# A change to a kernel

A Trainium2 kernel in Tile. Each change is traced through the code before it is run; then its result is given, and at the end why.

## The inputs

From the reference program:

~~~python
D_MODEL = 2048
BATCH = 1
SEQ = 256
DEPTH = 1
MEM_LEN = 256
EPS = 1e-6
NEG_INF = -1e30
D_FF = 5632
MIX_WIDTH = D_MODEL
GLA_WIDTH = MIX_WIDTH // 2
MOBA_WIDTH = MIX_WIDTH - GLA_WIDTH
GLA_HEADS = 4
GLA_DV = GLA_WIDTH // GLA_HEADS
GLA_DK = GLA_DV // 2
GLA_QK = GLA_HEADS * GLA_DK
GLA_GATE_RANK = 16
GLA_GATE_TAU = 16.0
GLA_CHUNK = 64
MOBA_DH = 128
MOBA_HEADS = MOBA_WIDTH // MOBA_DH
MOBA_BLOCK = 256
MOBA_TOPK = 3
MOBA_QCHUNK = 32
XATTN_HEADS = 4
XATTN_DH = 128
XATTN_WIDTH = XATTN_HEADS * XATTN_DH
IN_SPLITS = (GLA_QK, GLA_QK, GLA_WIDTH, GLA_WIDTH, GLA_GATE_RANK, MOBA_WIDTH, MOBA_WIDTH, MOBA_WIDTH)
W_IN_COLS = sum(IN_SPLITS)
kernel_name = "hymba_gla_moba_macaron_layer"
_drawn_inputs = setup_inputs
def setup_inputs(seed: int = 0) -> dict:
    key = jax.random.key(seed)
    ks = jax.random.split(key, 32)
    L = DEPTH
    def w(k, shape, fan_in):
        return jax.random.normal(k, shape, jnp.float32) * (fan_in ** -0.5)
    def gain(k, shape):
        return 1.0 + 0.05 * jax.random.normal(k, shape, jnp.float32)
    return {
        "x": jax.random.normal(ks[0], (BATCH, SEQ, D_MODEL), jnp.float32),
        "mem": jax.random.normal(ks[1], (BATCH, MEM_LEN, D_MODEL), jnp.float32),
        "ffn1_norm": gain(ks[2], (L, D_MODEL)),
        "ffn1_w_gate": w(ks[3], (L, D_MODEL, D_FF), D_MODEL),
        "ffn1_w_up": w(ks[4], (L, D_MODEL, D_FF), D_MODEL),
        "ffn1_w_down": w(ks[5], (L, D_FF, D_MODEL), D_FF),
        "mix_norm": gain(ks[6], (L, D_MODEL)),
        "w_in": w(ks[7], (L, D_MODEL, W_IN_COLS), D_MODEL),
        "gla_w_gate2": w(ks[8], (L, GLA_GATE_RANK, GLA_QK), GLA_GATE_RANK),
        "gla_b_gate2": 0.1 * jax.random.normal(ks[9], (L, GLA_QK), jnp.float32),
        "gla_out_norm": gain(ks[10], (L, GLA_DV)),
        "moba_q_norm": gain(ks[11], (L, MOBA_DH)),
        "moba_k_norm": gain(ks[12], (L, MOBA_DH)),
        "w_out": w(ks[13], (L, MIX_WIDTH, D_MODEL), MIX_WIDTH),
        "xattn_norm": gain(ks[14], (L, D_MODEL)),
        "mem_norm": gain(ks[15], (L, D_MODEL)),
        "xattn_w_q": w(ks[16], (L, D_MODEL, XATTN_WIDTH), D_MODEL),
        "xattn_w_kv": w(ks[17], (L, D_MODEL, 2 * XATTN_WIDTH), D_MODEL),
        "xattn_w_o": w(ks[18], (L, XATTN_WIDTH, D_MODEL), XATTN_WIDTH),
        "xattn_q_norm": gain(ks[19], (L, XATTN_DH)),
        "xattn_k_norm": gain(ks[20], (L, XATTN_DH)),
        "ffn2_norm": gain(ks[21], (L, D_MODEL)),
        "ffn2_w_gate": w(ks[22], (L, D_MODEL, D_FF), D_MODEL),
        "ffn2_w_up": w(ks[23], (L, D_MODEL, D_FF), D_MODEL),
        "ffn2_w_down": w(ks[24], (L, D_FF, D_MODEL), D_FF),
    }
def setup_inputs(seed=0):
    import zlib
    import numpy as np
    out = dict(_drawn_inputs(seed))
    spreads = {}
    factors = {'gla_b_gate2': 3.53,
     'gla_out_norm': 2.865,
     'moba_q_norm': 8.0,
     'moba_k_norm': 8.0,
     'xattn_norm': 8.0,
     'mem_norm': 8.0,
     'xattn_q_norm': 8.0,
     'xattn_k_norm': 8.0,
     'ffn2_norm': 3.029}
    for name, (base, spread) in spreads.items():
        noise = np.random.default_rng([zlib.crc32(name.encode()), seed]).standard_normal(out[name].shape)
        drawn = base * np.exp(spread * noise) if base else spread * noise
        out[name] = __import__('jax').numpy.asarray(drawn.astype(out[name].dtype))
    for name, factor in factors.items():
        out[name] = (out[name] * factor).astype(out[name].dtype)
    return out
~~~

## The kernel

This version passes the check below.

~~~python
import collections
from contextlib import ExitStack, contextmanager
import concourse.bass as bass
import concourse.tile as tile
from concourse import mybir
from concourse.masks import make_identity
from concourse._compat import with_exitstack
F32 = mybir.dt.float32
F32R = mybir.dt.float32r
BF16 = mybir.dt.bfloat16
AF = mybir.ActivationFunctionType
ALU = mybir.AluOpType
AX = mybir.AxisListType
PSUM = bass.MemoryType.PSUM
P = 128
D = 2048
T = 256
M = 256
NT = T // P
KC = D // P
DFF = 5632
NB = 512
EPS = 1e-6
NEG = -1e30
GH = 4
GDK = 128
GDV = 256
GQK = GH * GDK
GW = GH * GDV
RANK = 16
TAU = 16.0
CH = 64
NCH = T // CH
BH = 8
DH = 128
XH = 4
XW = XH * DH
OFF_Q, OFF_K, OFF_V, OFF_R = 0, GQK, 2 * GQK, 2 * GQK + GW
OFF_LR = OFF_R + GW
OFF_MQ = OFF_LR + RANK
OFF_MK = OFF_MQ + BH * DH
OFF_MV = OFF_MK + BH * DH
RAWS = 3
HIS = 6
T2K = 7
KINDS = "NSNSNSNN"
@with_exitstack
def hymba_layer(ctx: ExitStack, tc: tile.TileContext, x, mem, ffn1_norm, ffn1_w_gate, ffn1_w_up,
                ffn1_w_down, mix_norm, w_in, gla_w_gate2, gla_b_gate2, gla_out_norm, moba_q_norm,
                moba_k_norm, w_out, xattn_norm, mem_norm, xattn_w_q, xattn_w_kv, xattn_w_o,
                xattn_q_norm, xattn_k_norm, ffn2_norm, ffn2_w_gate, ffn2_w_up, ffn2_w_down, out):
    nc = tc.nc
    x, mem, out = x[0], mem[0], out[0]
    w1g, w1u, w1d = ffn1_w_gate[0], ffn1_w_up[0], ffn1_w_down[0]
    w2g, w2u, w2d = ffn2_w_gate[0], ffn2_w_up[0], ffn2_w_down[0]
    w_in, w_out = w_in[0], w_out[0]
    w_q, w_kv, w_o = xattn_w_q[0], xattn_w_kv[0], xattn_w_o[0]
    const = ctx.enter_context(tc.tile_pool(name="const", bufs=1))
    wp = ctx.enter_context(tc.tile_pool(name="wp", bufs=RAWS))
    act = ctx.enter_context(tc.tile_pool(name="act", bufs=1))
    small = ctx.enter_context(tc.tile_pool(name="small", bufs=2))
    pools = {}
    @contextmanager
    def phase(name, n_mm):
        with tc.tile_pool(name=f"mm{name}", bufs=n_mm, space=PSUM) as mm, \
                tc.tile_pool(name=f"aux{name}", bufs=8 - n_mm, space=PSUM) as aux, \
                tc.tile_pool(name=f"tmp{name}", bufs=2) as tmp, \
                tc.tile_pool(name=f"own{name}", bufs=1) as own:
            pools.update(mm=mm, aux=aux, tmp=tmp, own=own)
            yield
    count = [0]
    def nm(s):
        count[0] += 1
        return f"{s}_{count[0]}"
    x_sb = act.tile([P, NT, D], F32, tag="x", name="x_sb")
    norms = [ffn1_norm, mix_norm, xattn_norm, mem_norm, ffn2_norm]
    G1, GMIX, GX, GMEM, G2 = range(5)
    graw = const.tile([P, P], F32, name="graw")
    nc.sync.dma_start(graw[:KC, :], ffn1_norm.rearrange("o (c p) -> (o c) p", p=P))
    for t in range(NT):
        nc.sync.dma_start(x_sb[:, t, :NB], x[t * P:(t + 1) * P, :NB])
    warm = small.tile([P, 48], F32, tag="warm", name="warm", bufs=1)[:, :1]
    nc.vector.memset(warm, 0.0)
    nc.scalar.activation(warm, warm, AF.Silu)
    ident = const.tile([P, P], F32, name="ident")
    make_identity(nc, ident)
    gT1 = const.tile([P, 32], F32, name="gT1")[:, :KC]
    gT2 = const.tile([P, 96], F32, name="gT2")[:, :4 * KC + 4]
    gT = [gT1] + [gT2[:, i * KC:(i + 1) * KC] for i in range(4)]
    g_mq, g_mk, g_xq, g_xk = (gT2[:, 4 * KC + i:4 * KC + i + 1] for i in range(4))
    def turn_gains(src, dst, ps):
        n = src.shape[0]
        nc.tensor.transpose(ps[:, :n], src, ident[:n, :n])
        nc.scalar.activation(dst, ps[:, :n], AF.Copy)
    def aux_tile(shape):
        n = 1
        for s in shape[1:]:
            n *= s
        t = pools["aux"].tile([P, NB], F32, tag="aux", name=nm("aux"))[:, :n]
        if len(shape) == 3:
            t = t.rearrange("p (a b) -> p a b", a=shape[1])
        return t
    def act_tile(shape, tag, dtype=F32):
        return act.tile(shape, dtype, tag=tag, name=nm(tag))
    def own_tile(shape, tag, dtype=F32):
        return pools["own"].tile(shape, dtype, tag=tag, name=nm(tag))
    def tmp_tile(shape, tag, bufs=2, dtype=F32):
        return pools["tmp"].tile(shape, dtype, tag=tag, name=nm(tag), bufs=bufs)
    def half_kb(shape=(P, NB)):
        return tmp_tile(list(shape), "t2k", 8 if "mix" in pools else T2K)
    ahead = {}
    def raw_tile():
        return wp.tile([P, 4, NB], F32, tag="raw", name=nm("raw"))
    def load_raw(k0, c0, w, n=NB, step=4):
        raw = raw_tile()[:, :step, :n]
        nc.sync.dma_start(raw, w[k0 * P:(k0 + step) * P, c0:c0 + n].rearrange("(k p) n -> p k n", p=P))
        return raw
    def take_raw(k0, c0, w, n=NB, step=4):
        key = id(w), k0, c0
        return ahead.pop(key) if key in ahead else load_raw(k0, c0, w, n, step)
    def load_pair(k0, c0, wg, wu):
        raw = raw_tile()
        for dst, w in ((raw[:, 1:3, :], wg), (raw[:, 0:4:3, :], wu)):
            nc.sync.dma_start(dst, w[k0 * P:(k0 + 2) * P, c0:c0 + NB].rearrange("(k p) n -> p k n", p=P))
        return raw
    def split_to(hi, lo, src):
        nc.scalar.activation(hi, src, AF.Copy)
        nc.vector.tensor_tensor(lo, src, hi.bitcast(F32), op=ALU.subtract)
    def split_raw(raw):
        k, n = raw.shape[1:]
        bufs = 3 if "mix" in pools else HIS
        hi, lo = (tmp_tile([P, 2, NB], tag, bufs, F32R)[:, :k, :n] for tag in ("whi", "wlo"))
        split_to(hi, lo, raw)
        return [(hi[:, i, :], lo[:, i, :]) for i in range(k)]
    def mm3(p, a, w, start, stop):
        nc.tensor.matmul(p, a[0], w[0], start=start, stop=False)
        nc.tensor.matmul(p, a[0], w[1], start=False, stop=False)
        nc.tensor.matmul(p, a[1], w[0], start=False, stop=stop)
    def bank(n=NB):
        return pools["mm"].tile([P, NB], F32, tag="mm", name=nm("mm"))[:, :n]
    class Block:
        def __init__(self, a, w, c0, nk, done, w_k0=0, n=NB):
            self.a, self.w, self.c0, self.nk, self.w_k0, self.n = a, w, c0, nk, w_k0, n
            self.done = done
            self.ps = [bank(n) for _ in range(NT)]
        def step(self, k0, nk=4):
            hi, lo = self.a
            k2 = k0
            while k2 < k0 + nk:
                raw = take_raw(self.w_k0 + k2, self.c0, self.w, self.n, min(4, k0 + nk - k2))
                for i in range(0, raw.shape[1], 2):
                    ws = split_raw(raw[:, i:i + 2])
                    for t in range(NT):
                        s = slice(t * P, (t + 1) * P)
                        for k, w in enumerate(ws, k2 + i):
                            mm3(self.ps[t], (hi[:, k, s], lo[:, k, s]), w, k == 0,
                                k == self.nk - 1)
                k2 += raw.shape[1]
            pump()
            if k0 + nk == self.nk:
                self.done(self.ps)
    class Pair:
        def __init__(self, a, wg, wu, c0):
            self.a, self.wg, self.wu, self.c0 = a, wg, wu, c0
            self.p = {n: bank() for n in ("p1", "r6", "r7", "p2", "r5", "r3", "q4")}
            self.left = {n: KINDS.count("S") + (0 if n in ("p1", "r6", "r7") else 1) *
                         KINDS.count("N") for n in self.p}
            self.total = dict(self.left)
        def add(self, name, a, w, last):
            first = self.total[name] == self.left[name] and name not in self.begun
            self.begun.add(name)
            mm3(self.p[name], a, w, first, last and self.left[name] == 1)
            if last:
                self.left[name] -= 1
        begun = None
        def step(self, q):
            if self.begun is None:
                self.begun = set()
            a = self.a
            raw = load_pair(2 * q, self.c0, self.wg, self.wu)
            g, u2 = raw[:, 1:3], raw[:, 3:4]
            if KINDS[q] == "N":
                gs, us = split_raw(g), split_raw(raw[:, 0:4:3])
                for name, t, ws in (("p2", 0, gs), ("q4", 1, gs), ("r3", None, us), ("r5", 1, us)):
                    for i, w in enumerate(ws):
                        x = a.diff(2 * q + i) if t is None else a.plain(t, 2 * q + i)
                        self.add(name, x, w, i == 1)
            else:
                sa, sb = (tmp_tile([P, 2, NB], "st") for _ in range(2))
                nc.vector.tensor_tensor(sa, raw[:, 1:4:2], raw[:, 0:1].to_broadcast([P, 2, NB]),
                                        op=ALU.add)
                nc.vector.tensor_tensor(sb[:, 0:1], sa[:, 0:1], u2, op=ALU.add)
                nc.vector.tensor_tensor(sb[:, 1, :], sb[:, 0, :], raw[:, 2, :], op=ALU.add)
                gs, (us,) = split_raw(g), split_raw(u2)
                sums = split_raw(sa) + split_raw(sb)
                e, o = 2 * q, 2 * q + 1
                for name, x, w in (("p1", a.plain(0, e), gs[0]), ("p2", a.plain(0, o), gs[1]),
                                   ("r3", a.comb(3, q), us),
                                   ("r5", a.comb(0, q), sums[0]), ("r7", a.comb(2, q), sums[1]),
                                   ("r6", a.comb(1, q), sums[2]), ("q4", a.plain(1, o), sums[3])):
                    self.add(name, x, w, True)
            pump()
        def early(self):
            self.p1, self.v2, self.v3 = half_kb(), half_kb(), half_kb()
            nc.scalar.activation(self.p1, self.p["p1"], AF.Copy)
            nc.vector.tensor_tensor(self.v2, self.p["r6"], self.p1, op=ALU.subtract)
            nc.vector.tensor_tensor(self.v3, self.p["r7"], self.v2, op=ALU.add)
        def gates(self):
            c = half_kb()
            nc.vector.tensor_tensor(c, self.p["p2"], self.p1, op=ALU.add)
            yield c
            c = half_kb()
            nc.vector.tensor_tensor(c, self.p["q4"], self.v3, op=ALU.subtract)
            yield c
        def ups(self):
            c = self.v2
            nc.vector.tensor_tensor(c, self.p["r3"], c, op=ALU.add)
            nc.vector.tensor_tensor(c, self.p["r5"], c, op=ALU.add)
            yield c
            c = self.v3
            nc.vector.tensor_tensor(c, self.p["r5"], c, op=ALU.add)
            yield c
    behind = collections.deque()
    def pump():
        while behind:
            try:
                next(behind[0])
                return
            except StopIteration:
                behind.popleft()
    def drain():
        while behind:
            pump()
    def run_blocks(specs, late=False, gap=4):
        specs = list(specs)
        if late:
            pair = [Block(*sp) for sp in specs[:2]]
            for b in pair:
                for k in range(0, b.nk - gap, gap):
                    b.step(k, gap)
            drain()
            for b in pair:
                b.step(b.nk - gap, gap)
            specs = specs[2:]
        for sp in specs:
            b = Block(*sp)
            for k in range(0, b.nk, 4):
                b.step(k)
    def rsqrt_of(ss, n, tag):
        shape = list(ss.shape)
        v = small.tile(shape, F32, tag="v", name=nm("v"))
        r = small.tile(shape, F32, tag=tag + "r", name=nm("r"))
        q = small.tile(shape, F32, tag="q", name=nm("q"))
        nc.vector.tensor_scalar(v, ss, 1.0 / n, EPS, op0=ALU.mult, op1=ALU.add)
        nc.scalar.activation(r, v, AF.Sqrt)
        nc.vector.reciprocal(r, r)
        nc.vector.tensor_tensor(q, r, r, op=ALU.mult)
        nc.vector.tensor_tensor(q, q, v, op=ALU.mult)
        nc.vector.tensor_scalar(q, q, -0.5, 1.5, op0=ALU.mult, op1=ALU.add)
        nc.vector.tensor_tensor(r, r, q, op=ALU.mult)
        return r
    def sumsq(src, dst):
        junk = tmp_tile([P, NB], "junk", 1, BF16)
        n = src.shape[-1]
        nc.scalar.activation(junk[:, :n], src, AF.Square, accum_out=dst)
    def norm_block(c, j, t, gi, hi, lo, ss, pt=None):
        pt = aux_tile([P, 4, P]) if pt is None else pt.rearrange("p (a b) -> p a b", a=4)
        for i in range(4):
            nc.tensor.transpose(pt[:, i, :], c[:, i * P:(i + 1) * P], ident)
        xg = tmp_tile([P, 4, P], "xg", 2 if "mix" in pools else 3)
        g = gT[gi][:, 4 * j:4 * j + 4]
        nc.vector.tensor_tensor(xg, pt, g[:, :, None].to_broadcast([P, 4, P]), op=ALU.mult)
        s = (slice(None), slice(4 * j, 4 * j + 4), slice(t * P, (t + 1) * P))
        split_to(hi[s], lo[s], xg)
        sumsq(c, ss[:, t, j:j + 1])
        return xg
    def finish_norm(ss):
        tot = small.tile([P, NT], F32, tag="sst", name=nm("sst"))
        nc.vector.tensor_reduce(tot, ss, axis=AX.X, op=ALU.add)
        return rsqrt_of(tot, D, "n")
    class Normed:
        def __init__(self, gi, pairs=False):
            self.gi, self.pairs, self.hi = gi, pairs, None
        def begin(self):
            self.hi, self.lo = (act_tile([P, KC, T], tag, F32R) for tag in ("xhi", "xlo"))
            self.ss = small.tile([P, NT, 4], F32, tag="ss", name=nm("ss"))
            if self.pairs:
                self.s = [q for q in range(KC // 2) if KINDS[q] == "S"]
                self.n = [q for q in range(KC // 2) if KINDS[q] == "N"]
                self.e = [own_tile([P, len(self.s), 4, P], t, F32R) for t in ("eh", "el")]
                self.d = [own_tile([P, len(self.n), 2, P], t, F32R) for t in ("dh", "dl")]
        def block(self, j, spare=(None, None)):
            if self.hi is None:
                self.begin()
            x = [norm_block(x_sb[:, t, j * NB:(j + 1) * NB], j, t, self.gi, self.hi, self.lo,
                            self.ss, spare[t]) for t in range(NT)]
            if self.pairs:
                for q in (2 * j, 2 * j + 1):
                    self.sums(q, [y[:, 2 * q - 4 * j:2 * q - 4 * j + 2, :] for y in x])
            if j == 3:
                self.rstd = finish_norm(self.ss)
        def sums(self, q, x):
            f = tmp_tile([P, 4, P], "xg", 3)
            if KINDS[q] == "S":
                for out, x0, x1 in ((f[:, 0], x[1][:, 0], x[1][:, 1]),
                                    (f[:, 1], x[0][:, 0], f[:, 0]),
                                    (f[:, 2], x[1][:, 0], x[0][:, 0]),
                                    (f[:, 3], x[0][:, 1], f[:, 1])):
                    nc.vector.tensor_tensor(out, x0, x1, op=ALU.subtract)
                i = self.s.index(q)
                split_to(self.e[0][:, i], self.e[1][:, i], f)
            else:
                f = f[:, :2]
                nc.vector.tensor_tensor(f, x[0], x[1], op=ALU.subtract)
                i = self.n.index(q)
                split_to(self.d[0][:, i], self.d[1][:, i], f)
        def plain(self, t, k):
            s = slice(t * P, (t + 1) * P)
            return self.hi[:, k, s], self.lo[:, k, s]
        def comb(self, c, q):
            return tuple(e[:, self.s.index(q), c] for e in self.e)
        def diff(self, k):
            return tuple(d[:, self.n.index(k // 2), k % 2] for d in self.d)
        def behind(self, j):
            self.block(j)
            yield
        def __iter__(self):
            return iter((self.hi, self.lo))
    def ffn(a, wg, wu, wd, after):
        for b0, b1 in ((0, 4), (4, 8), (8, 11)):
            nk = 4 * (b1 - b0)
            hh = act_tile([P, KC, T], "bighi", F32R)
            hl = act_tile([P, KC, T], "biglo", F32R)
            def turn(b, h):
                for t in range(NT):
                    pt = aux_tile([P, 4, P])
                    for i in range(4):
                        nc.tensor.transpose(pt[:, i, :], h[t][:, i * P:(i + 1) * P], ident)
                    s = (slice(None), slice(4 * (b - b0), 4 * (b - b0) + 4),
                         slice(t * P, (t + 1) * P))
                    split_to(hh[s], hl[s], pt)
                    if t == 0:
                        yield
                yield
            sg = {}
            def gate_done(ps):
                for t in range(NT):
                    sg[t] = half_kb()
                    nc.scalar.activation(sg[t], ps[t], AF.Silu, scale=a.rstd[:, t:t + 1])
            def up_done(ps):
                h = [half_kb() for _ in range(NT)]
                for t in range(NT):
                    nc.vector.scalar_tensor_tensor(h[t], ps[t], a.rstd[:, t:t + 1], sg[t],
                                                   op0=ALU.mult, op1=ALU.mult)
                behind.append(turn(0, h))
            if b0 == 0:
                run_blocks([(a, wg, 0, KC, gate_done), (a, wu, 0, KC, up_done)], late=True)
            for b in range(max(b0, 1), b1):
                pair = Pair(a, wg, wu, b * NB)
                for q in range(KC // 2):
                    pair.step(q)
                    if q == KINDS.rindex("S"):
                        pair.early()
                h = []
                for t, (g, u) in enumerate(zip(list(pair.gates()), list(pair.ups()))):
                    r = a.rstd[:, t:t + 1]
                    nc.scalar.activation(g, g, AF.Silu, scale=r)
                    nc.vector.scalar_tensor_tensor(u, u, r, g, op0=ALU.mult, op1=ALU.mult)
                    h.append(u)
                behind.append(turn(b, h))
            def down_done(j):
                def f(ps):
                    for t in range(NT):
                        c = x_sb[:, t, j * NB:(j + 1) * NB]
                        nc.vector.scalar_tensor_tensor(c, ps[t], 0.5, c, op0=ALU.mult, op1=ALU.add)
                        if b1 == 11:
                            after(j, t)
                return f
            run_blocks([((hh, hl), wd, j * NB, nk, down_done(j), 4 * b0) for j in range(4)],
                       late=True)
    phases = [phase("a", 7)]
    phases[0].__enter__()
    def next_phase(name, n_mm):
        phases.pop().__exit__(None, None, None)
        phases.append(phase(name, n_mm))
        phases[0].__enter__()
    turn_gains(graw[:KC, :], gT1, bank())
    n1 = Normed(G1, True)
    def load_x(j):
        nc.sync.dma_start(x_sb[:, :, j * NB:(j + 1) * NB],
                          x[:, j * NB:(j + 1) * NB].rearrange("(t p) n -> p t n", p=P))
    def start():
        for j in range(1, 4):
            n1.block(j)
            yield
    def load_st(k0):
        raw = ahead[id(w1g), k0, 0] = tmp_tile([P, 2, NB], "st")
        nc.sync.dma_start(raw, w1g[k0 * P:(k0 + 2) * P, :NB].rearrange("(k p) n -> p k n", p=P))
    load_st(0)
    load_x(1)
    load_st(2)
    load_x(2)
    ahead[id(w1g), 4, 0] = load_raw(4, 0, w1g)
    load_x(3)
    ahead[id(w1g), 8, 0] = load_raw(8, 0, w1g)
    n1.block(0, (bank(), bank()))
    behind.append(start())
    pump()
    graw2 = half_kb()[:4 * KC + 4, :P]
    for i, g in enumerate(norms[1:]):
        nc.gpsimd.dma_start(graw2[i * KC:(i + 1) * KC, :], g.rearrange("o (c p) -> (o c) p", p=P))
    for i, g in enumerate((moba_q_norm, moba_k_norm, xattn_q_norm, xattn_k_norm)):
        nc.gpsimd.dma_start(graw2[4 * KC + i:4 * KC + i + 1, :], g)
    def other_gains():
        turn_gains(graw2, gT2, aux_tile([P, NB]))
        yield
    behind.append(other_gains())
    n2 = Normed(GMIX)
    def after1(j, t):
        if t == NT - 1:
            behind.append(n2.behind(j))
    ffn(n1, w1g, w1u, w1d, after1)
    next_phase("b", 4)
    pools["mix"] = True
    m_cum = pools["own"].tile([P, P], F32R, name="m_cum")
    m_tail = pools["own"].tile([P, P], F32R, name="m_tail")
    m_ch = pools["own"].tile([P, P], F32R, name="m_ch")[:, :2]
    mask = tmp_tile([P, P], "at", 4)
    nc.gpsimd.memset(mask, 1.0 / TAU)
    nc.gpsimd.affine_select(out=mask, in_=mask, compare_op=ALU.is_ge, fill=0.0, base=0,
                            pattern=[[1, P]], channel_multiplier=-1)
    nc.gpsimd.memset(mask[:CH, CH:], 0.0)
    nc.gpsimd.tensor_copy(m_cum, mask)
    mask = tmp_tile([P, P], "at", 4)
    nc.gpsimd.memset(mask, 1.0 / TAU)
    nc.gpsimd.affine_select(out=mask, in_=mask, compare_op=ALU.is_gt, fill=0.0, base=0,
                            pattern=[[-1, P]], channel_multiplier=1)
    nc.gpsimd.memset(mask[CH:, :CH], 0.0)
    nc.gpsimd.tensor_copy(m_tail, mask)
    mask = tmp_tile([P, P], "at", 4)[:, :2]
    nc.gpsimd.memset(mask, 0.0)
    nc.gpsimd.memset(mask[:CH, 0:1], 1.0 / TAU)
    nc.gpsimd.memset(mask[CH:, 1:2], 1.0 / TAU)
    nc.gpsimd.tensor_copy(m_ch, mask)
    early = own_tile([P, BH, T], "s8d")
    bg = early[:, 0:2].rearrange("p a b -> p (a b)")
    nc.sync.dma_start(bg, gla_b_gate2.to_broadcast([P, GQK]))
    go = pools["own"].tile([P, GDV], F32, name="go")
    nc.sync.dma_start(go, gla_out_norm.to_broadcast([P, GDV]))
    wg2 = early[:RANK, 2:4].rearrange("p a b -> p (a b)")
    nc.sync.dma_start(wg2, gla_w_gate2[0])
    oh = act_tile([P, KC, T], "bighi", F32R)
    ol = act_tile([P, KC, T], "biglo", F32R)
    v_sb = own_tile([P, NT, GW], "s8a")
    rg = own_tile([P, NT, GW], "s8b")
    qkT = own_tile([P, 2, GH, T], "s8c")
    ktail = own_tile([P, NT, GQK], "s4a")
    decay = own_tile([P, GH, P // GH], "decay")[:, :, :NCH]
    E = {}
    def scaled(dst, ps, rstd):
        for t in range(NT):
            nc.scalar.activation(dst(t), ps[t], AF.Copy, scale=rstd[:, t:t + 1])
    def v_done(j):
        return lambda ps: scaled(lambda t: v_sb[:, t, j * NB:(j + 1) * NB], ps, n2.rstd)
    R_CUTS = (0, 344, 688, GW)
    def r_done(j):
        c0, c1 = R_CUTS[j], R_CUTS[j + 1]
        def f(ps):
            if j == 2:
                lr = tmp_tile([P, NT, RANK], "S", 6)
                for t in range(NT):
                    nc.vector.tensor_scalar(lr[:, t, :], ps[t][:, c1 - c0:], n2.rstd[:, t:t + 1],
                                            None, op0=ALU.mult)
                behind.append(gates(lr))
            for t in range(NT):
                nc.scalar.activation(rg[:, t, c0:c1], ps[t][:, :c1 - c0], AF.Silu,
                                     scale=n2.rstd[:, t:t + 1])
                if j == 1:
                    c = rg[:, t, :].rearrange("p (h n) -> p h n", h=GH)
                    nc.gpsimd.tensor_tensor(c, c, go[:, None, :].to_broadcast([P, GH, GDV]),
                                            op=ALU.mult)
        return f
    def gates(lr):
        lrT = tmp_tile([RANK, NT, P], "S", 6)
        la = [tmp_tile([P, GQK], "t2k", 8, F32R) for _ in range(NT)]
        ll = own_tile([P, NT, GQK], "s4b", F32R)
        pt = aux_tile([P, NT, P])
        for t in range(NT):
            nc.tensor.transpose(pt[:RANK, t, :], lr[:, t, :], ident)
        nc.vector.tensor_copy(lrT, pt[:RANK])
        yield
        z = [tmp_tile([P, GQK], "xg") for _ in range(NT)]
        e = ktail
        for t in range(NT):
            pz = aux_tile([P, GQK])
            nc.tensor.matmul(pz, lrT[:, t, :], wg2, start=True, stop=True)
            nc.vector.tensor_tensor(z[t], pz, bg, op=ALU.add)
            nc.vector.scalar_tensor_tensor(e[:, t, :], z[t], -1.0, z[t], op0=ALU.mult, op1=ALU.min)
        yield
        nc.scalar.activation(e, e, AF.Exp)
        nc.scalar.activation(e, e, AF.Ln, bias=1.0)
        yield
        for t in range(NT):
            nc.vector.scalar_tensor_tensor(z[t], z[t], 0.0, e[:, t, :], op0=ALU.min,
                                           op1=ALU.subtract)
            split_to(la[t], ll[:, t, :], z[t])
        yield
        for t in range(NT):
            pb = aux_tile([P, GQK])
            nc.tensor.matmul(pb, m_cum, la[t], start=True, stop=False)
            nc.tensor.matmul(pb, m_cum, ll[:, t, :], start=False, stop=True)
            E["q", t] = half_kb()
            E["k", t] = half_kb()
            E["t", t] = half_kb()
            nc.scalar.activation(E["q", t], pb, AF.Exp)
            nc.scalar.activation(E["k", t], pb, AF.Exp, scale=-1.0)
            pb = aux_tile([P, GQK])
            nc.tensor.matmul(pb, m_tail, la[t], start=True, stop=False)
            nc.tensor.matmul(pb, m_tail, ll[:, t, :], start=False, stop=True)
            nc.scalar.activation(E["t", t], pb, AF.Exp)
            yield
        pd = aux_tile([P, GH, NCH])
        for h in range(GH):
            for t in range(NT):
                for i, src in enumerate((la[t], ll[:, t, :])):
                    nc.tensor.matmul(pd[:, h, 2 * t:2 * t + 2], src[:, h * GDK:(h + 1) * GDK],
                                     m_ch, start=i == 0, stop=i == 1)
        nc.scalar.activation(decay, pd, AF.Exp)
        yield
    def turn4(src, dst):
        for t in range(NT):
            pt = aux_tile([P, 4, P])
            for i in range(4):
                nc.tensor.transpose(pt[:, i, :], src[t][:, i * P:(i + 1) * P], ident)
            nc.vector.tensor_copy(dst[:, :, t * P:(t + 1) * P], pt)
        yield
    def q_done(ps):
        qd = [tmp_tile([P, GQK], "xg") for _ in range(NT)]
        rq = small.tile([P, NT], F32, tag="rq", name=nm("rq"))
        nc.vector.tensor_scalar(rq, n2.rstd, GDK ** -0.5, None, op0=ALU.mult)
        for t in range(NT):
            nc.vector.scalar_tensor_tensor(qd[t], ps[t], rq[:, t:t + 1], E["q", t], op0=ALU.mult,
                                           op1=ALU.mult)
        behind.append(turn4(qd, qkT[:, 0]))
    def k_done(ps):
        ki = [tmp_tile([P, GQK], "xg") for _ in range(NT)]
        for t in range(NT):
            r = n2.rstd[:, t:t + 1]
            nc.vector.scalar_tensor_tensor(ki[t], ps[t], r, E["k", t], op0=ALU.mult, op1=ALU.mult)
            nc.vector.scalar_tensor_tensor(ktail[:, t, :], ps[t], r, E["t", t], op0=ALU.mult,
                                           op1=ALU.mult)
        behind.append(turn4(ki, qkT[:, 1]))
        behind.append(gla())
    def gla():
        S, at, o = {}, {}, {}
        def first(h):
            for c in range(NCH - 1):
                t, r = divmod(c, 2)
                rows = slice(r * CH, (r + 1) * CH)
                pu = aux_tile([P, GDV])
                nc.tensor.matmul(pu, ktail[rows, t, h * GDK:(h + 1) * GDK],
                                 v_sb[rows, t, h * GDV:(h + 1) * GDV], start=True, stop=True)
                S[h, c + 1] = tmp_tile([P, GDV], "S", 6)
                if c == 0:
                    nc.vector.tensor_copy(S[h, 1], pu)
                else:
                    nc.vector.scalar_tensor_tensor(S[h, c + 1], S[h, c], decay[:, h, c:c + 1], pu,
                                                   op0=ALU.mult, op1=ALU.add)
            for t in range(NT):
                s = slice(t * P, (t + 1) * P)
                pa = aux_tile([P, P])
                nc.tensor.matmul(pa, qkT[:, 1, h, s], qkT[:, 0, h, s], start=True, stop=True)
                a = at[h, t] = tmp_tile([P, P], "at", 4)
                nc.gpsimd.memset(a[:CH, CH:], 0.0)
                nc.gpsimd.memset(a[CH:, :CH], 0.0)
                nc.scalar.activation(a[:CH, :CH], pa[:CH, :CH], AF.Copy)
                nc.scalar.activation(a[CH:, CH:], pa[CH:, CH:], AF.Copy)
                nc.gpsimd.affine_select(out=a, in_=a, compare_op=ALU.is_ge, fill=0.0, base=0,
                                        pattern=[[1, P]], channel_multiplier=-1)
        def second(h):
            po = aux_tile([P, NT, GDV])
            ss = small.tile([P, NT], F32, tag="gss", name=nm("gss"))
            for t in range(NT):
                nc.tensor.matmul(po[:, t, :], at[h, t], v_sb[:, t, h * GDV:(h + 1) * GDV],
                                 start=t == 0, stop=False, skip_group_check=True)
                for r in range(2):
                    c = 2 * t + r
                    if c:
                        nc.tensor.matmul(po[r * CH:(r + 1) * CH, t, :],
                                         qkT[:, 0, h, c * CH:(c + 1) * CH], S[h, c],
                                         start=False, stop=c == NCH - 1, skip_group_check=True)
            for t in range(NT):
                sumsq(po[:, t, :], ss[:, t:t + 1])
            ro = rsqrt_of(ss, GDV, "o")
            for t in range(NT):
                o[h, t] = tmp_tile([P, GDV], "o", 3)
                nc.vector.scalar_tensor_tensor(o[h, t], po[:, t, :], ro[:, t:t + 1],
                                               rg[:, t, h * GDV:(h + 1) * GDV],
                                               op0=ALU.mult, op1=ALU.mult)
        def third(h):
            pt = aux_tile([P, 2, T])
            for i in range(2):
                for t in range(NT):
                    nc.tensor.transpose(pt[:, i, t * P:(t + 1) * P],
                                        o[h, t][:, i * P:(i + 1) * P], ident)
            split_to(oh[:, 2 * h:2 * h + 2, :], ol[:, 2 * h:2 * h + 2, :], pt)
        for i in range(GH + 2):
            if i < GH:
                first(i)
                yield
            if 0 <= i - 2 < GH:
                third(i - 2)
                yield
            if 0 <= i - 1 < GH:
                second(i - 1)
                yield
    def head_norm(ps, rstd, gain, dst, then=None):
        qs = [half_kb() for _ in range(NT)]
        scaled(lambda t: qs[t], ps, rstd)
        for t in range(NT):
            sq = tmp_tile([P, NB], "xg")
            nc.scalar.activation(sq, qs[t], AF.Square)
            ss = small.tile([P, 4], F32, tag="hss", name=nm("hss"))
            nc.vector.tensor_reduce(ss, sq.rearrange("p (h n) -> p h n", h=4), axis=AX.X,
                                    op=ALU.add)
            r = rsqrt_of(ss, DH, "h")
            q3 = qs[t].rearrange("p (h n) -> p h n", h=4)
            nc.vector.tensor_tensor(q3, q3, r[:, :, None].to_broadcast([P, 4, DH]), op=ALU.mult)
        def turn():
            yield
            for t in range(NT):
                pt = aux_tile([P, 4, P])
                for i in range(4):
                    nc.tensor.transpose(pt[:, i, :], qs[t][:, i * P:(i + 1) * P], ident)
                nc.vector.tensor_scalar(dst[:, :, t * P:(t + 1) * P], pt, gain, None, op0=ALU.mult)
            yield
        behind.append(turn())
        if then is not None:
            behind.append(then)
    def softmax_rows(p, segs):
        sums = small.tile([P, 2], F32, tag="sums", name=nm("sums"))
        for i, s in enumerate(segs):
            m = small.tile([P, 1], F32, tag="mx", name=nm("mx"))
            nc.vector.tensor_reduce(m, p[:, s], axis=AX.X, op=ALU.max, negate=True)
            nc.scalar.activation(p[:, s], p[:, s], AF.Exp, bias=m, accum_out=sums[:, i:i + 1])
        nc.vector.reciprocal(sums, sums)
        for i, s in enumerate(segs):
            nc.vector.tensor_scalar(p[:, s], p[:, s], sums[:, i:i + 1], None, op0=ALU.mult)
    mixer = {}
    def moba_scores(heads):
        pT = mixer["pT"]
        p = {}
        def turn(h):
            pt = aux_tile([P, 3, P])
            for i in range(3):
                nc.tensor.transpose(pt[:, i, :], p[h][:, i, :], ident)
            nc.vector.tensor_copy(pT[:, h % 5], pt)
        for h in heads:
            psx = aux_tile([P, 3 * P])
            nc.tensor.matmul(psx[:, :P], mixer["mqT"][:, h, :P], mixer["mkT"][:, h, :P], start=True,
                             stop=True)
            nc.tensor.matmul(psx[:, P:], mixer["mqT"][:, h, P:], mixer["mkT"][:, h, :], start=True,
                             stop=True)
            p[h] = half_kb((P, 4, P))
            pf = p[h].rearrange("p a b -> p (a b)")
            nc.scalar.activation(pf[:, :3 * P], psx, AF.Copy, scale=DH ** -0.5)
            diag = p[h].rearrange("p (a b) n -> p a b n", a=2)[:, :, 0, :]
            nc.gpsimd.affine_select(out=diag, in_=diag, compare_op=ALU.is_ge, fill=NEG, base=0,
                                    pattern=[[0, 2], [-1, P]], channel_multiplier=1)
            softmax_rows(pf, (slice(0, P), slice(P, 3 * P)))
            if h - 1 in p:
                turn(h - 1)
            yield
        turn(heads[-1])
        yield
    def moba_out(heads):
        mv, pT = mixer["mv"], mixer["pT"]
        for h in heads:
            po = aux_tile([P, T])
            nc.tensor.matmul(po, mv[:, 0, h * DH:(h + 1) * DH], pT[:, h % 5, 0:2, :], start=True,
                             stop=False, skip_group_check=True)
            nc.tensor.matmul(po[:, P:], mv[:, 1, h * DH:(h + 1) * DH], pT[:, h % 5, 2, :],
                             start=False, stop=True, skip_group_check=True)
            split_to(oh[:, 8 + h, :], ol[:, 8 + h, :], po)
    def moba_second():
        it = moba_scores(range(4, 8))
        for h in range(4):
            moba_out([h])
            next(it)
            yield
        yield from it
    def mq_done(j):
        def f(ps):
            if j == 0:
                mixer["mqT"] = own_tile([P, BH, T], "s8d")
            head_norm(ps, n2.rstd, g_mq, mixer["mqT"][:, 4 * j:4 * j + 4, :])
        return f
    def mk_done(j):
        def f(ps):
            if j == 0:
                drain()
                mixer["mkT"] = own_tile([P, BH, T], "s8c")
                mixer["pT"] = own_tile([P, 5, 3, P], "s8b")
            head_norm(ps, n2.rstd, g_mk, mixer["mkT"][:, 4 * j:4 * j + 4, :],
                      moba_scores(range(4)) if j == 0 else None)
        return f
    def mv_done(j):
        def f(ps):
            if j == 0:
                drain()
                mixer["mv"] = own_tile([P, NT, BH * DH], "s8a")
            scaled(lambda t: mixer["mv"][:, t, j * NB:(j + 1) * NB], ps, n2.rstd)
            if j == 0:
                behind.append(moba_second())
        return f
    def in_block(off, done, n=NB):
        return (n2, w_in, off, KC, done, 0, n)
    def r_block(j):
        n = R_CUTS[j + 1] - R_CUTS[j] + (RANK if j == 2 else 0)
        return in_block(OFF_R + R_CUTS[j], r_done(j), n)
    run_blocks([r_block(2), in_block(OFF_V, v_done(0)), in_block(OFF_V + NB, v_done(1)),
                r_block(0), r_block(1), in_block(OFF_Q, q_done), in_block(OFF_K, k_done),
                in_block(OFF_MQ, mq_done(0)), in_block(OFF_MQ + NB, mq_done(1)),
                in_block(OFF_MK, mk_done(0)), in_block(OFF_MK + NB, mk_done(1)),
                in_block(OFF_MV, mv_done(0)), in_block(OFF_MV + NB, mv_done(1))], late=True)
    class Halves:
        def __init__(self, tags):
            self.parts = [own_tile([P, 8, M], t, F32R) for t in tags]
        def __getitem__(self, i):
            p, k, s = i
            if isinstance(k, slice):
                return self.parts[k.start // 8][p, k.start % 8:k.start % 8 + k.stop - k.start, s]
            return self.parts[k // 8][p, k % 8, s]
    memory = {}
    def moba_last():
        for h in (4, 6):
            moba_out([h, h + 1])
            yield
    def mem_norm_steps():
        def load(j):
            mb = [half_kb() for _ in range(NT)]
            for t in range(NT):
                nc.sync.dma_start(mb[t], mem[t * P:(t + 1) * P, j * NB:(j + 1) * NB])
            return mb
        mb = load(0)
        yield
        am = memory["a"] = Halves(("s8b", "s8c")), Halves(("s8d", "s8a"))
        ss = small.tile([P, NT, 4], F32, tag="ssm", name=nm("ss"))
        for j in range(4):
            nxt = load(j + 1) if j < 3 else None
            for t in range(NT):
                norm_block(mb[t], j, t, GMEM, *am, ss)
            mb = nxt
            yield
        memory["rstd"] = finish_norm(ss)
    n3 = Normed(GX)
    def add_done(n, j, more=None):
        def f(ps):
            for t in range(NT):
                c = x_sb[:, t, j * NB:(j + 1) * NB]
                nc.vector.tensor_tensor(c, ps[t], c, op=ALU.add)
            behind.append(n.behind(j))
            if more is not None:
                behind.append(more())
        return f
    drain()
    behind.append(moba_last())
    run_blocks([((oh, ol), w_out, j * NB, KC, add_done(n3, j, mem_norm_steps if j == 1 else None))
                for j in range(4)], late=True)
    drain()
    am = memory["a"]
    xqT = own_tile([P, XH, T], "s4a")
    xkT = own_tile([P, XH, M], "s4b")
    xpv = act_tile([P, 6, 2, T], "bighi")
    xv = xpv[:, 4:].rearrange("p a b c -> p a (b c)")
    xo = act_tile([P, 2, XH, T], "biglo", F32R)
    xo_h, xo_l = xo[:, 0], xo[:, 1]
    def read_scores():
        p = {}
        def turn(h):
            pt = aux_tile([P, 2, T])
            for t in range(NT):
                for k in range(2):
                    nc.tensor.transpose(pt[:, k, t * P:(t + 1) * P], p[h][:, 2 * t + k, :], ident)
            nc.vector.tensor_copy(xpv[:, h], pt)
        for h in range(XH):
            psx = aux_tile([P, NT, M])
            for t in range(NT):
                nc.tensor.matmul(psx[:, t, :], xqT[:, h, t * P:(t + 1) * P], xkT[:, h, :],
                                 start=True, stop=True)
            p[h] = half_kb((P, 4, P))
            pf = p[h].rearrange("p a b -> p (a b)")
            nc.scalar.activation(pf, psx.rearrange("p a b -> p (a b)"), AF.Copy, scale=DH ** -0.5)
            softmax_rows(pf, (slice(0, M), slice(M, 2 * M)))
            if h:
                turn(h - 1)
            yield
        turn(XH - 1)
        yield
    def read_out(heads):
        for h in heads:
            po = aux_tile([P, T])
            for k in range(2):
                nc.tensor.matmul(po, xv[:, k, h * DH:(h + 1) * DH], xpv[:, h, k, :], start=k == 0,
                                 stop=k == 1)
            split_to(xo_h[:, h, :], xo_l[:, h, :], po)
        yield
    def xv_done(j):
        def f(ps):
            scaled(lambda t: xv[:, t, j * 2 * DH:(j + 1) * 2 * DH], ps, memory["rstd"])
            behind.append(read_out((2 * j, 2 * j + 1)))
        return f
    run_blocks([(am, w_kv, 0, KC, lambda ps: head_norm(ps, memory["rstd"], g_xk, xkT)),
                (n3, w_q, 0, KC, lambda ps: head_norm(ps, n3.rstd, g_xq, xqT, read_scores())),
                (am, w_kv, XW, KC, xv_done(0), 0, 2 * DH),
                (am, w_kv, XW + 2 * DH, KC, xv_done(1), 0, 2 * DH)])
    next_phase("c", 7)
    del pools["mix"]
    n4 = Normed(G2, True)
    run_blocks([((xo_h, xo_l), w_o, j * NB, XH, add_done(n4, j)) for j in range(4)], late=True,
               gap=2)
    def after2(j, t):
        nc.sync.dma_start(out[t * P:(t + 1) * P, j * NB:(j + 1) * NB],
                          x_sb[:, t, j * NB:(j + 1) * NB])
    ffn(n4, w2g, w2u, w2d, after2)
    phases.pop().__exit__(None, None, None)
_INS = ["x", "mem", "ffn1_norm", "ffn1_w_gate", "ffn1_w_up", "ffn1_w_down", "mix_norm", "w_in",
        "gla_w_gate2", "gla_b_gate2", "gla_out_norm", "moba_q_norm", "moba_k_norm", "w_out",
        "xattn_norm", "mem_norm", "xattn_w_q", "xattn_w_kv", "xattn_w_o", "xattn_q_norm",
        "xattn_k_norm", "ffn2_norm", "ffn2_w_gate", "ffn2_w_up", "ffn2_w_down"]
_OUTS = [((1, 256, 2048), "float32")]
def kernel(**inputs):
    import numpy as _np
    import concourse.bacc as _bacc
    import concourse.tile as _tile
    from concourse import mybir as _mybir
    from concourse.bass_utils import run_bass_kernel_spmd as _run
    nc = _bacc.Bacc("TRN2", target_bir_lowering=False, num_devices=1)
    arrays, args = {}, []
    for name in _INS:
        a = _np.ascontiguousarray(inputs[name])
        arrays[f"in_{name}_dram"] = a
        args.append(nc.dram_tensor(f"in_{name}_dram", a.shape, _mybir.dt.from_np(a.dtype), kind="ExternalInput").ap())
    for i, (shape, dtype) in enumerate(_OUTS):
        dt = _mybir.dt.from_np(_np.dtype(dtype))
        args.append(nc.dram_tensor(f"out_{i}_dram", shape, dt, kind="ExternalOutput").ap())
    with _tile.TileContext(nc) as tc:
        hymba_layer(tc, *args)
    r = _run(nc, [arrays], core_ids=[0])
    got = tuple(r.results[0][f"out_{i}_dram"] for i in range(len(_OUTS)))
    return got[0]
~~~

## The check

Each version is built for the chip and then run in the instruction-level simulator with its race detector on. The run must end, and the outputs must be finite and agree with the reference within bounds. A version can fail by a data race, a semaphore race, a deadlock, NaN or inf, wrong values, a read of memory that it has not written, or a refusal by the build. The simulator fills memory that was never written with NaN and refuses most reads of bytes that still belong to an earlier tile. Tile gives a tile its slot at its first write; tiles of one tag take their slots in the order in which the code first writes them, while other ready work may be reordered; a deadlock over slots is found when the kernel is built. The race detector takes semaphore waits and drains, with what follows from them, as order. Queue order serves between TensorE's matmuls and transposes, except in the row-tile case below; on another engine it does not order a compute instruction's write after an earlier compute instruction's read, whatever the distance. It also counts as data races, when nothing orders them, two engines on one PSUM bank and 32-partition quadrant, reads included; two matmuls from different row tiles of one tiling mode into one bank and quadrant; and two Pool instructions in which different Q7 cores both read or both write the same 16 partitions, the cores being counted from each operand's start partition. A wait on an engine's compute instruction covers its earlier compute instructions. Most reads of SBUF or PSUM bytes last written under another tensor's name are refused, padding included.

## Change 1, to the kernel above

~~~diff
--- before.py
+++ after.py
@@ -123,9 +123,10 @@
         for dst, w in ((raw[:, 1:3, :], wg), (raw[:, 0:4:3, :], wu)):
             nc.sync.dma_start(dst, w[k0 * P:(k0 + 2) * P, c0:c0 + NB].rearrange("(k p) n -> p k n", p=P))
         return raw
+    last, first = [], []
     def split_to(hi, lo, src):
-        nc.scalar.activation(hi, src, AF.Copy)
-        nc.vector.tensor_tensor(lo, src, hi.bitcast(F32), op=ALU.subtract)
+        return (nc.scalar.activation(hi, src, AF.Copy),
+                nc.vector.tensor_tensor(lo, src, hi.bitcast(F32), op=ALU.subtract))
     def split_raw(raw):
         k, n = raw.shape[1:]
         bufs = 3 if "mix" in pools else HIS
@@ -144,6 +145,11 @@
             self.done = done
             self.ps = [bank(n) for _ in range(NT)]
         def step(self, k0, nk=4):
+            with ExitStack() as stack:
+                while first:
+                    stack.enter_context(tc.issue_after(first.pop()))
+                self.products(k0, nk)
+        def products(self, k0, nk):
             hi, lo = self.a
             k2 = k0
             while k2 < k0 + nk:
@@ -271,7 +277,7 @@
         g = gT[gi][:, 4 * j:4 * j + 4]
         nc.vector.tensor_tensor(xg, pt, g[:, :, None].to_broadcast([P, 4, P]), op=ALU.mult)
         s = (slice(None), slice(4 * j, 4 * j + 4), slice(t * P, (t + 1) * P))
-        split_to(hi[s], lo[s], xg)
+        last[:] = [i.ins for i in split_to(hi[s], lo[s], xg)]
         sumsq(c, ss[:, t, j:j + 1])
         return xg
     def finish_norm(ss):
@@ -294,11 +300,13 @@
                 self.begin()
             x = [norm_block(x_sb[:, t, j * NB:(j + 1) * NB], j, t, self.gi, self.hi, self.lo,
                             self.ss, spare[t]) for t in range(NT)]
+            if j == 3:
+                self.rstd = finish_norm(self.ss)
+            return x
+        def all_sums(self, j, x):
             if self.pairs:
                 for q in (2 * j, 2 * j + 1):
                     self.sums(q, [y[:, 2 * q - 4 * j:2 * q - 4 * j + 2, :] for y in x])
-            if j == 3:
-                self.rstd = finish_norm(self.ss)
         def sums(self, q, x):
             f = tmp_tile([P, 4, P], "xg", 3)
             if KINDS[q] == "S":
@@ -322,7 +330,7 @@
         def diff(self, k):
             return tuple(d[:, self.n.index(k // 2), k % 2] for d in self.d)
         def behind(self, j):
-            self.block(j)
+            self.all_sums(j, self.block(j))
             yield
         def __iter__(self):
             return iter((self.hi, self.lo))
@@ -384,14 +392,15 @@
         phases.pop().__exit__(None, None, None)
         phases.append(phase(name, n_mm))
         phases[0].__enter__()
-    turn_gains(graw[:KC, :], gT1, bank())
     n1 = Normed(G1, True)
     def load_x(j):
         nc.sync.dma_start(x_sb[:, :, j * NB:(j + 1) * NB],
                           x[:, j * NB:(j + 1) * NB].rearrange("(t p) n -> p t n", p=P))
     def start():
+        n1.all_sums(0, x0)
+        yield
         for j in range(1, 4):
-            n1.block(j)
+            n1.all_sums(j, n1.block(j))
             yield
     def load_st(k0):
         raw = ahead[id(w1g), k0, 0] = tmp_tile([P, 2, NB], "st")
@@ -403,9 +412,11 @@
     ahead[id(w1g), 4, 0] = load_raw(4, 0, w1g)
     load_x(3)
     ahead[id(w1g), 8, 0] = load_raw(8, 0, w1g)
-    n1.block(0, (bank(), bank()))
+    with tc.manual_schedule(engines={nc.scalar.engine, nc.vector.engine}):
+        turn_gains(graw[:KC, :], gT1, bank())
+        x0 = n1.block(0, (bank(), bank()))
+    first.extend(last)
     behind.append(start())
-    pump()
     graw2 = half_kb()[:4 * KC + 4, :P]
     for i, g in enumerate(norms[1:]):
         nc.gpsimd.dma_start(graw2[i * KC:(i + 1) * KC, :], g.rearrange("o (c p) -> (o c) p", p=P))
~~~

### Trace

1. Inventory of the diff.
- `last, first = [], []` are new Python lists, and `split_to` now returns its two instructions (ACT copy, DVE subtract).
- `Block.step` enters `tc.issue_after` for whatever is in `first`, then calls `products`, which is the old body with its `pump()`.
- `norm_block` stores the last split's `.ins` values in `last`.
- `Normed.block` no longer calls `sums`. It returns the `xg` tiles, and `all_sums` does the sums (tag `xg`, tiles `eh/el/dh/dl`).
- `behind(j)` calls both.
- `turn_gains` for `gT1` moves after the first loads, inside `manual_schedule`, with `n1.block(0, ...)`.
- `start()` gains a first stage `n1.all_sums(0, x0)` followed by `yield`.
- The bare `pump()` after `behind.append(start())` is gone.

2. Names. Does a new closure name collide? `Pair.add` has its own local `first` and parameter `last`. `gla` defines its own local `first(h)`. `Block.step` binds neither, so it sees the outer list. `norm_block` assigns through `last[:]`, so it mutates the outer list. No collision.

3. Edges. `first.extend(last)` holds two instructions, the ACT copy and the DVE subtract for t = 1 of block 0. The first `Block.step` pops both and places same-engine edges on everything traced in it. Can that form a cycle? Those splits depend on the transposes, `gT1`, `x_sb` block 0 and `xg`. None of these depends on work traced in the step. The subtract needs the ACT copy, which is earlier in program order too. No cycle follows.

4. `gT1`. Is it written before the DVE multiply reads it? `turn_gains(graw[:KC, :], gT1, bank())` is first in the manual region, and `norm_block` reads `gT[0]` afterwards. `ident` is made well above. Tile tracks the cross-engine dependencies. The three banks taken (one for gains, two for `spare`) come from seven `mm` slots, and all are released after their readers. Closed.

5. `xg` slots. The tag has 3 bufs outside the mixer. Block 0 takes two for `x0`. These stay live until `all_sums(0, x0)`. Does anything between write a new `xg`? The first `Block.step(0)` takes `whi`, `wlo`, `st` and `raw` only. Then `all_sums` runs q = 0 (`KINDS[0]` is "N"), whose `f` takes the third slot and is released after its split. q = 1 ("S") takes that free slot while both `x0` tiles are still read. Two live plus one is three. After that, block 1 takes the slots released by `x0`. No slot cycle.

6. Sequence of the generator, passing version. `behind` holds `start()`. The bare `pump()` emits `n1.block(1)`, writing `hi/lo[:, 4:8]`. Then `ffn` calls `run_blocks(..., late=True)` with gap 4, so the gate block runs k = 0, 4, 8:
- `step(0)` reads chunks 0..3, then its pump emits block 2 (chunks 8..11).
- `step(4)` reads 4..7, then its pump emits block 3 (chunks 12..15).
- `step(8)` reads 8..11.

Every chunk is written in program order before it is read.

7. Same sequence after the change. Nothing pumps between `behind.append(start())` and `ffn`; the lines there only load `graw2` and append `other_gains()`.
- `step(0)`: `products(0, 4)` reads `hi[:, 0..3]`, written by block 0. The while loop takes two ahead tiles of 2 chunks (k0 = 0 and 2). `pump()` stands after the loop, so it runs once: `next(start())` does `n1.all_sums(0, x0)` and yields. Block 1 is not emitted.
- `step(4)`: `take_raw(4, ...)` returns the ahead raw tile with 4 chunks. `mm3(self.ps[t], (hi[:, k, s], lo[:, k, s]), ...)` runs for k = 4..7, t = 0, 1. Only afterwards does the pump emit `n1.block(1)`.
- `step(8)`: reads k = 8..11. Only after it does the pump emit block 2.

8. Could another line write `hi[:, 4:8]` before `step(4)`? The writers of `xhi/xlo` are `split_to(hi[s], lo[s], xg)` with `s` covering chunks `4*j..4*j+3`. Only `n1.block(0)` has run, giving chunks 0..3. `all_sums` writes its `xg` temporaries and `eh/el/dh/dl` only. `begin()` merely creates tiles and fills nothing. Could the scheduler place block 1 earlier? Dependencies follow trace order, so a later write to bytes an earlier instruction reads is a write-after-read and stays behind it. The matmuls of `step(4)` therefore read `xhi/xlo` chunks 4..7 before any write. This is the first use of both tags, so no older contents exist there either.

9. Extent. The up block starts after three gate pumps: sums 0, block 1, block 2. Its chunks 4..11 come from blocks 1 and 2, so they are written in time; its `step(0)` emits block 3. The late `step(12)` of each is behind `drain()`. So the gate block alone is hit, on chunks 4..11. `n1.rstd` is set in block 3, before `gate_done`. The later uses through `behind(j)` keep block and sums in one stage and are unaffected.

10. Weighing. The names, edges, banks and `xg` slots close. The removed `pump()` together with the added stage in `start()` shifts every later block by one or two steps. The gate matmuls of `step(4)` then read stationary operand bytes that nothing has written, on every schedule. The NaN fill would carry this into `ps` as a consequence, but the first fault is the read of unwritten memory. The forecast is a failure by that read.

Verdict before the run: it reads memory that it has not written, or goes out of bounds (chance of passing: 3 in 100).

### Result

The version read memory that it had not written, or went out of bounds.

~~~text
RuntimeError: Attempt to read data for sbuf tensor xhi_8_112 (id: 16) accessed memory that's uninitialized
~~~

## Trying a fix

Step 7 found it: `xhi_8_112` is the `xhi` tile of `n1`, and the gate block's `step(4)` reads its chunks 4..7 before block 1 is emitted. The added `yield` delays that block; merging the stages keeps block 0's sums behind the first products.

~~~diff
--- before.py
+++ after.py
@@ -399,5 +399,4 @@
     def start():
         n1.all_sums(0, x0)
-        yield
         for j in range(1, 4):
             n1.all_sums(j, n1.block(j))
~~~

The pumps of gate steps 0, 4 and 8 now emit blocks 1, 2 and 3, each before the step that reads its chunks. The `xg` first writes keep their order: two for `x0`, one per sum, then block 1, within three slots. Block 1 now falls under the first step's two issue edges, which point only at earlier splits, so no cycle follows. A fault in the manual region that the failed run hid is the remaining risk. Chance of passing: 90 in 100.

The patched version passed the check.

The run confirms that the patched version is free of the reported read and that no second fault shows in the check; it was not run on a chip. The patch cures the order and adds no wait of its own. It gives up only the separate stage for block 0's sums: they share one pump with block 1, still behind the products of `step(0)`. No other `yield` needs mending.

## Why change 1 failed

The deciding rule comes from the code: `Block.step` issues its products first and calls `pump()` last, so a block must be emitted before the step that reads its chunks begins; that step's own pump comes too late. The original kernel had two protections, the bare `pump()` and a generator whose every stage emitted a block; by count either alone is enough. A chip would be harmed: the gate matmuls are issued ahead of the writes, which must wait for those reads, so the gate sums would use whatever SBUF held.

The trace in hindsight. Step 7 decided it, with step 8 excluding another writer. Step 5 is false in "takes `whi`, `wlo`, `st` and `raw` only": both inputs of `step(0)` come from `ahead`, so of these four it newly takes only `whi` and `wlo`. Step 7 is false in "the lines there only load `graw2` and append `other_gains()`": `n2` and `after1` are also defined there, though they emit nothing. Step 9's extent, chunks 4..11 of the gate block, recounts correctly. Step 10 is false in "by one or two steps": each of blocks 1, 2 and 3 comes exactly two pumps later than before, one for the removed `pump()` and one for the added stage. The trace did not examine what `manual_schedule` does; the patched version keeps it and the `issue_after` edges, and its run shows that they build and pass.

To carry over. When a generator of deferred work gains a stage or loses a pump, recount for each consumer step which stage has been emitted before it, and compare the indices it reads with those already written.
